# A change to a kernel

A Trainium2 kernel in raw Bass. Each change is traced through the code before it is run; then its result is given, and at the end why.

## The inputs

From the reference program:

~~~python
D_MODEL = 1024
BATCH = 1
SEQ = 1024
DEPTH = 2
DEC_BATCH = 8
DEC_SEQ = 8
PAST_LEN = 8192
PAGE_SIZE = 128
EPS = 1e-6
A_HEADS = 4
A_DK = 128
A_DV = 128
A_CONV = 4
A_CHUNK = 64
B_HEADS = 8
B_N = 64
B_LORA_W = 64
B_LORA_A = 64
B_GN_EPS = 64e-5
B_DECAY_SCALE = math.exp(-0.5)
C_HEADS = 8
C_DQK = 64
C_DV = 128
C_CHUNK = 64
C_GATE_CAP = 15.0
A_KEY = A_HEADS * A_DK
A_VAL = A_HEADS * A_DV
A_QKV = 2 * A_KEY + A_VAL
B_W = B_HEADS * B_N
C_QK = C_HEADS * C_DQK
C_V = C_HEADS * C_DV
A_COLS = A_QKV + A_VAL + 2 * A_HEADS
B_COLS = 4 * B_W + B_LORA_W + B_LORA_A
P0 = A_COLS + B_COLS
MIX0 = A_VAL + B_W
P1 = 2 * C_QK + 3 * C_V + 2 * C_HEADS
MIX1 = C_V
kernel_name = 'hybrid_gdn_rwkv7_mlstm_decode_step'
_drawn_inputs = setup_inputs
def setup_inputs(seed: int = 0) -> dict:
    key = jax.random.key(seed)
    ks = jax.random.split(key, 32)
    f32 = jnp.float32
    nrm = lambda i, shape, scale: scale * jax.random.normal(ks[i], shape, f32)
    dt = jnp.exp(jax.random.uniform(ks[14], (A_HEADS,), f32, math.log(1e-3), math.log(1e-1)))
    return {
        'x_prompt': nrm(0, (BATCH, SEQ, D_MODEL), 1.0),
        'x_sample': nrm(1, (DEC_BATCH, DEC_SEQ, D_MODEL), 1.0),
        'state_gdn_conv': nrm(2, (DEC_BATCH, A_CONV - 1, A_QKV), 1.0),
        'state_gdn': nrm(3, (DEC_BATCH, A_HEADS, A_DK, A_DV), 0.5),
        'state_rwkv_shift': nrm(4, (DEC_BATCH, D_MODEL), 1.0),
        'state_rwkv': nrm(5, (DEC_BATCH, B_HEADS, B_N, B_N), 0.3),
        'state_mlstm_c': nrm(6, (DEC_BATCH, C_HEADS, C_DQK, C_DV), 0.3),
        'state_mlstm_n': nrm(7, (DEC_BATCH, C_HEADS, C_DQK), 0.3),
        'state_mlstm_m': nrm(8, (DEC_BATCH, C_HEADS), 0.5),
        'norm0_w': 1.0 + nrm(9, (D_MODEL,), 0.02),
        'w_in0': nrm(10, (D_MODEL, P0), D_MODEL ** -0.5),
        'w_out0': nrm(11, (MIX0, D_MODEL), MIX0 ** -0.5),
        'gdn_conv_w': nrm(12, (A_CONV, A_QKV), A_CONV ** -0.5),
        'gdn_a_log': jnp.log(jax.random.uniform(ks[13], (A_HEADS,), f32, 1.0, 16.0)),
        'gdn_dt_bias': dt + jnp.log(-jnp.expm1(-dt)),
        'gdn_norm_w': 1.0 + nrm(15, (A_DV,), 0.02),
        'rwkv_mu': jax.random.uniform(ks[16], (B_COLS,), f32, 0.0, 1.0),
        'rwkv_w0': nrm(17, (B_W,), 0.5),
        'rwkv_w2': nrm(18, (B_LORA_W, B_W), 0.5 * B_LORA_W ** -0.5),
        'rwkv_a0': nrm(19, (B_W,), 0.1),
        'rwkv_a2': nrm(20, (B_LORA_A, B_W), 0.5 * B_LORA_A ** -0.5),
        'rwkv_k_k': 0.85 + nrm(21, (B_W,), 0.05),
        'rwkv_k_a': 1.0 + nrm(22, (B_W,), 0.05),
        'rwkv_r_k': nrm(23, (B_HEADS, B_N), 0.1),
        'rwkv_ln_w': 1.0 + nrm(24, (B_W,), 0.02),
        'rwkv_ln_b': nrm(25, (B_W,), 0.01),
        'norm1_w': 1.0 + nrm(26, (D_MODEL,), 0.02),
        'w_in1': nrm(27, (D_MODEL, P1), D_MODEL ** -0.5),
        'w_out1': nrm(28, (MIX1, D_MODEL), MIX1 ** -0.5),
        'mlstm_b_i': nrm(29, (C_HEADS,), 0.1),
        'mlstm_b_f': jnp.linspace(3.0, 6.0, C_HEADS, dtype=f32) + nrm(30, (C_HEADS,), 0.1),
        'norm_f_w': 1.0 + nrm(31, (D_MODEL,), 0.02),
    }
def setup_inputs(seed=0):
    import zlib
    import numpy as np
    out = dict(_drawn_inputs(seed))
    spreads = {}
    factors = {}
    for name, (base, spread) in spreads.items():
        noise = np.random.default_rng([zlib.crc32(name.encode()), seed]).standard_normal(out[name].shape)
        drawn = base * np.exp(spread * noise) if base else spread * noise
        out[name] = __import__('jax').numpy.asarray(drawn.astype(out[name].dtype))
    for name, factor in factors.items():
        out[name] = (out[name] * factor).astype(out[name].dtype)
    return out
~~~

## The kernel

This version passes the check below. Parts that the changes do not touch are left out, as marked.

~~~python
import math
from contextlib import ExitStack
import concourse.bass as bass
from concourse import mybir
F32 = mybir.dt.float32
F32R = mybir.dt.float32r
ALU = mybir.AluOpType
ACT = mybir.ActivationFunctionType
AX_X = mybir.AxisListType.X
P = 128
D = 1024
KT = D // P
SEQ = 1024
TILES = SEQ // P
DB, DS = 8, 8
SR = DB * DS
TOK = SEQ + SR
XC = TOK + DB
XW = (TILES + 1) * P
# ... lines 20 to 28 left out
CH, CQK, CV = 8, 64, 128
CAP = 15.0
# ... lines 31 to 33 left out
THIRDS = ((0, 364), (364, 364), (728, TOK - 728))
# ... lines 35 to 58 left out
def products(pe, out, w, x, first, last):
    pe.matmul(out, w[0], x[0], start=first, stop=False)
    pe.matmul(out, w[0], x[1], start=False, stop=False)
    return pe.matmul(out, w[1], x[0], start=False, stop=last)
# ... lines 63 to 65 left out
def phase_norm(nc, K, x_prompt, x_sample, shift, norm_w, p_shift, s_shift, w_in0, conv_w, conv_state, a_log, dt_bias):
    with ExitStack() as ctx:
        sb = lambda n, s: ctx.enter_context(nc.sbuf_tensor(n, s, F32))
        ev = Events(nc, ctx, "n_")
# ... lines 70 to 75 left out
        w_in, ssq, mean, rstd, norm, turned, high, low, shifts, consts, tmp, prev_rows, next_in = [ev(n) for n in (
# ... lines 77 to 79 left out
        with nc.Block() as block:
            @block.sync
            def _(sp):
# ... lines 83 to 103 left out
            def _(pool):
# ... lines 105 to 154 left out
            def _(act):
# ... lines 156 to 174 left out
            def _(dve):
# ... lines 176 to 208 left out
            def _(pe):
# ... lines 210 to 227 left out
def w_block(w, col, n):
    return w.rearrange("(kt p) c -> p kt c", p=P)[:, :, bass.ds(col, n)]
# ... lines 230 to 234 left out
def phase_gdn_in(nc, K, w_in, S, p_conv, s_conv, lora):
    with ExitStack() as ctx:
        sb = lambda n, s: ctx.enter_context(nc.sbuf_tensor("a_" + n, s, F32))
        sem = Events(nc, ctx, "a_")
        W, WP, wg, gp, rows = K.W, K.WP, K.wg, K.gp, K.rows
        parts = lambda n, s: [ctx.enter_context(nc.sbuf_tensor(f"a_{n}{h}", s, F32R)) for h in "hl"]
        wgp = ctx.enter_context(nc.sbuf_tensor("a_wgp", [P, KT, 4 * AH], F32R))
        gT = sb("gt", [4 * AH, XW])
        both = sb("both", [4 * AH, 2 * AH])
# ... lines 244 to 259 left out
        bank = K.bank
        w_ld = [sem(f"w_ld{m}") for m in range(4)]
        proj = [sem(f"proj{m}") for m in range(4)]
        evac = [sem(f"evac{m}") for m in range(3)]
# ... lines 264 to 272 left out
        high = [sem(f"high{m}") for m in range(4)]
        low = [sem(f"low{m}") for m in range(4)]
        z_t, z_kept, z_last = sem("z_t"), sem("z_kept"), sem("z_last")
        g_high, g_low, g_rows = sem("g_high"), sem("g_low"), sem("g_rows")
        next_p = sem("next_p")
        halo, tailed, tails_t, tails_kept, tails_out, par, pre_t, pre_k, gates, gate_a, gate_v, padded, dseq, pseq = [sem(n) for n in (
# ... lines 279 to 284 left out
        with nc.Block() as block:
            @block.sync
            def _(sp):
# ... lines 288 to 293 left out
                def load(m, j):
                    sp.wait_ge(low[m], j + 1)
                    alone(sp, K)
                    last = isinstance(j, int) and j == AH - 1
                    at = ACOLS + (4 if m == 0 else m) * BW if last else m * AKEY + (j + 1) * P
                    sp.dma_start(W[m][:, :, :], w_block(w_in, at, P)).then_inc(w_ld[m], 16)
# ... lines 300 to 331 left out
            def _(pool):
# ... lines 333 to 373 left out
            def _(act):
# ... lines 375 to 430 left out
                def body(j, more):
# ... lines 432 to 456 left out
                    for m in range(2):
                        act.wait_ge(logn[m], 3 * (j + 1))
                        act.activation(T[m][:, :], T[m][:, :], ACT.Exp, scale=-0.5,
                                       bias=-0.5 * math.log(P) if m == 0 else 0.0).then_inc(rs[m], 1)
# ... lines 461 to 469 left out
            def _(dve):
# ... lines 471 to 535 left out
            def _(pe):
# ... lines 537 to 642 left out
def phase_rwkv_in(nc, K, w_in, w2, a2, S):
    with ExitStack() as ctx:
        sb = lambda n, s: ctx.enter_context(nc.sbuf_tensor("b_" + n, s, F32))
        sem = Events(nc, ctx, "b_")
        W, WP, lora, par_rows, mu_rows = K.W, K.WP, K.lora, K.par_rows[64:84, :], K.par_rows[96:113, :]
        U = [sb(f"u{m}", [P, 1 + SEQ]) for m in range(4)]
        US = [sb(f"us{m}", [P, DB, 1 + DS]) for m in range(4)]
        X = [sb(f"x{m}", [P, TOK]) for m in range(4)]
# ... lines 651 to 655 left out
        bank = K.bank
        w_ld = [sem(f"w_ld{m}") for m in range(4)]
        proj = [sem(f"proj{m}") for m in range(4)]
        evac = [sem(f"evac{m}") for m in range(4)]
# ... lines 660 to 662 left out
        high = [sem(f"high{m}") for m in range(4)]
# ... lines 664 to 675 left out
        with nc.Block() as block:
            @block.sync
            def _(sp):
# ... lines 679 to 701 left out
            def _(pool):
# ... lines 703 to 720 left out
            def _(act):
# ... lines 722 to 745 left out
                def body(j, more):
# ... lines 747 to 770 left out
                    for g, (c, n) in enumerate(GROUPS):
                        src = bank[6 + g][:, 0:n] if g < 2 else bank[2][:, SUM:SUM + n]
                        act.activation(E3[:, c:c + n], src, ACT.Ln, bias=EPS).then_inc(ssq_free, 1)
                    act.wait_ge(ssq_free, 3 * (j + 1))
                    act.activation(E3[:, :], E3[:, :], ACT.Exp, scale=-0.5).then_inc(rs, 1)
                    act.wait_ge(gc, j + 1)
                    act.activation(E1[:, :], G[:, :], ACT.Exp).then_inc(expo, 1)
                    act.wait_ge(gsub, j + 1)
                    act.wait_ge(stored[1], 16 * j)
                    act.activation(E2[:, :], lw[:, :], ACT.Exp).then_inc(expo, 1)
                    act.wait_ge(kk_ready, j + 1)
                    act.activation(E3[:, :], G[:, :], ACT.Exp, scale=-1.0).then_inc(expo, 1)
                    act.activation(K.rw_in[:, bass.ds(j, 1), :], K.rw_mid[:, bass.ds(j, 1), :], ACT.Exp).then_inc(ends, 1)
                    act.activation(K.rw_out[:, bass.ds(j, 1), 0:TILES], G[:, P - 1:SEQ:P], ACT.Exp).then_inc(ends, 1)
                    act.activation(K.rw_out[:, bass.ds(j, 1), TILES:TILES + DB], G[:, SEQ + DS - 1:TOK:DS], ACT.Exp).then_inc(ends, 1)
# ... lines 786 to 789 left out
                act.activation(E1[:, :], X[3][:, :], ACT.Tanh, scale=0.5).then_inc(gt, 1)
            @block.vector
            def _(dve):
# ... lines 793 to 804 left out
                def blend(m, dst, col, n):
                    dve.wait_ge(evac[m], n)
# ... lines 807 to 820 left out
                def body(j, more):
# ... lines 822 to 834 left out
                    dve.tensor_tensor(lw[:, :], G[:, :], lw[:, :], ALU.subtract).then_inc(gsub, 1)
# ... lines 836 to 858 left out
                    dve.tensor_tensor(X[0][:, :], X[0][:, :], E1[:, :], ALU.mult).then_inc(outs[0], 1)
# ... lines 860 to 867 left out
                    dve.tensor_tensor(X[1][:, :], X[1][:, :], E3[:, :], ALU.mult).then_inc(outs[3], 1)
# ... lines 869 to 879 left out
            def _(pe):
                pe.transpose(bank[7][:, 0:17], mu_rows, K.ident[96:113, 96:113]).then_inc(turned, 1)
                pe.transpose(bank[6][:, 32:52], par_rows, K.ident[64:84, 64:84]).then_inc(turned, 1)
                def project(m, k, before_last, before_second=None):
                    b0 = 3 * (m % 2)
                    if not isinstance(k, int) or k > 0:
                        pe.wait_ge(high[m], k)
                        pe.wait_ge(low[m], k)
                    for g, (c, n) in enumerate(THIRDS):
                        if isinstance(k, int) and k == 1 and m == 0:
                            pe.wait_ge(evac[0], g + 1)
# ... lines 891 to 900 left out
                def gate(half, j):
# ... lines 902 to 905 left out
                    mm.then_inc(gate_mm, 1)
# ... lines 907 to 912 left out
                def squares(i):
                    pe.wait_ge(sq, i + 1)
                    pe.wait_ge(gate_t, 6 * i + 6)
                    pe.wait_ge(evac[2], 3 * i + 3)
# ... lines 917 to 922 left out
                def body(j, more):
# ... lines 924 to 931 left out
                    pe.wait_ge(evac[2], 3 * j)
                    project(0, j + 1, read_squares, (lambda: squares(j - 1)) if later else None)
                    pe.wait_ge(ssq_free, 3 * j)
                    if later:
                        pe.wait_ge(evac[1], 3 * j)
                        pe.wait_ge(lora_in, 32 * j)
                    else:
                        pe.wait_ge(lo_a, 1)
                        pe.wait_ge(par_kept, 2)
                        pe.wait_ge(evac[1], 3)
# ... lines 942 to 944 left out
                    pe.wait_ge(evac[0], 3 * j + 6)
# ... lines 946 to 949 left out
                    pe.wait_ge(evac[1], 3 * j + 3)
# ... lines 951 to 957 left out
                pe.wait_ge(evac[1], 3 * NP)
                project(3, 0, read_a, lambda: squares(NP - 1))
                pe.wait_ge(evac[2], 3 * NP)
# ... lines 961 to 966 stand in the diff
INV_OPS = 17
def phase_mix0(nc, K, rows, w_out, norm_w, gdn_norm, ln_w, ln_b, x_prompt, x_sample, gdn0, rwkv0, S,
               p_gdn, p_rwkv, s_gdn, s_rwkv):
    with ExitStack() as ctx:
        sb = lambda n, s: ctx.enter_context(nc.sbuf_tensor("c_" + n, s, F32))
        ev = Events(nc, ctx, "c_")
        bank = K.bank
# ... lines 974 to 983 left out
        SCs = [sb(f"sc{b}", [P, UNITS, 4, P]) for b in range(2)]
# ... lines 985 to 1025 left out
        def sync_program(sp, part):
# ... lines 1027 to 1050 left out
            def load_x(c, T):
                x = x_prompt[0, c:c + T, :] if T == P else x_sample.rearrange("b t d -> (b t) d")
                sp.dma_start(XR[0:T, :], x).then_inc(ev("ld_x"), 16)
            def gather(i, quads):
                n = i + 1
                sp.wait_ge(ev("nt"), n)
                sp.wait_ge(ev("sc"), 8 * n)
# ... lines 1058 to 1093 left out
            sp.wait_ge(ev("g_st"), 48)
            load_gates(0, P)
            for t, v in ((nw, norm_w), (gnw, gdn_norm), (lnw, ln_w), (lnb, ln_b)):
# ... lines 1097 to 1103 stand in the diff
                sp.wait_ge(ev("z5"), n)
                load_qk(t * P, size(t))
# ... lines 1106 to 1111 stand in the diff
                    sp.wait_ge(ev("stored"), 16 * (i - 1))
                    load_x((i - 1) * P, P)
                    keep_xn(i - 2, P)
# ... lines 1115 to 1243 left out
        def act_program(act, part):
# ... lines 1245 to 1259 left out
            def gates(t, T):
                n = t + 1
                act.wait_ge(ev("gcol_mm"), n)
                act.activation(g[0:T, :], bank[at(1, t)][0:T, 0:AH], ACT.Copy).then_inc(ev("g"), 1)
                act.wait_ge(ev("wr"), t)
                act.activation(eg[0:T, :], bank[at(1, t)][0:T, 0:AH], ACT.Exp).then_inc(ev("eg"), 1)
                act.wait_ge(ev("dm"), n)
                act.activation(dec[0:T, :, 0:T], dec[0:T, :, 0:T], ACT.Exp).then_inc(ev("dec"), 1)
                act.wait_ge(ev("qg"), t)
                act.activation(eGB[:, :, 0:T], v4(at(0, t), P, T), ACT.Exp).then_inc(ev("egb"), 1)
                act.wait_ge(ev("state_a"), max(t - 1, 0))
                act.activation(ege[t % 2][:, :], v4(at(0, t), P, T)[:, :, T - 1], ACT.Exp).then_inc(ev("ege"), 1)
# ... lines 1272 to 1277 left out
            def values(t, T):
# ... lines 1279 to 1281 left out
                act.activation(Br[0:T, :], bank[4][0:T, :], ACT.Copy, scale=-1.0).then_inc(ev("br"), 1)
# ... lines 1283 to 1290 left out
                act.activation(Gr[0:T, :], bank[7][0:T, :], ACT.Copy, scale=0.5).then_inc(ev("gr"), 1)
# ... lines 1292 to 1317 left out
            def column(q):
                n, b, c, w = third(q)
                x, u, col = GX[n % 2], GU[n % 2], slice(13 + n, 14 + n)
                act.wait_ge(ev("g_mm"), q)
                if n == 2:
                    act.wait_ge(ev("g_st"), 16)
                w = min(w, SEQ - c)
                act.activation(x[:, c:c + w], bank[b][:, 0:w], ACT.Copy, scale=K.omus[:, col])
                ins = act.activation(u[:, 1 + c:1 + c + w], bank[b][:, 0:w], ACT.Copy, scale=K.mus[:, col])
                if q % 3 == 2:
                    new = bank[b][:, w:w + SR].rearrange("p (b t) -> p b t", b=DB)
                    act.activation(sample(x), new, ACT.Copy, scale=K.omus[:, col])
                    act.wait_ge(ev("g_col"), q)
                    act.activation(sample(u, 1)[:, :, 1:DS], new[:, :, 0:DS - 1], ACT.Copy, scale=K.mus[:, col])
                    ins = act.activation(sample(u, 1)[:, :, 0], bank[b][:, w + SR:w + SR + DB], ACT.Copy, scale=K.mus[:, col])
                ins.then_inc(ev("g_col"), 1)
# ... lines 1334 to 1424 left out
        def dve_program(dve, part):
# ... lines 1426 to 1624 left out
            def gate_mix(n):
                dve.wait_ge(ev("g_col"), 3 * n + 3)
# ... lines 1627 to 1774 left out
            dve.tensor_tensor(OR[0:SR, AKEY:D], OR[0:SR, AKEY:D], gw[0:SR, :], ALU.mult).then_inc(ev("ob2"), 1)
# ... lines 1776 to 1795 left out
        def pe_program(pe, part):
            def end_rows(f, T, banks):
                pe.wait_ge(ev("oa"), f + 1)
                pe.wait_ge(ev("ob"), f + 1)
                for c in range(KT):
                    mm = pe.transpose(v4(banks[c // 4], P, T)[:, c % 4, :], OR[0:T, c * P:(c + 1) * P], K.ident[0:T, 0:T])
                mm.then_inc(ev("ot_mm"), 1)
# ... lines 1803 to 1809 stand in the diff
                                   start=(kt == 0), stop=(kt == KT - 1))
                if kts[-1] == KT - 1:
                    mm.then_inc(ev("prj"), 1)
            def end_norm(f, T):
                pe.wait_ge(ev("xn1"), f + 1)
                for c in range(KT):
                    mm = pe.transpose(v4(c // 4, P, T)[:, c % 4, :], xn[0:T, c * P:(c + 1) * P], K.ident[0:T, 0:T])
                mm.then_inc(ev("nt_mm"), 1)
            def gates(t, T):
                caus = K.causal if T == P else K.causal_s
                pe.wait_ge(ev("xk"), max(t - 2, 0))
                if t == 1:
                    pe.wait_ge(ev("gr"), 1)
                for h in range(AH):
                    mm = pe.matmul(v4(at(0, t), P, T)[:, h, :], K.logd[0:T, t, h:h + 1].broadcast_to([T, P]), caus[0:T, 0:T], start=True, stop=True)
                mm.then_inc(ev("gB"), 1)
                pe.matmul(bank[at(1, t)][0:T, 0:AH], caus[0:T, 0:T], K.logd[0:T, t, :], start=True, stop=True).then_inc(ev("gcol_mm"), 1)
# ... lines 1827 to 1834 left out
            def score(t, T, h):
# ... lines 1836 to 1840 left out
                if h in (2, 3) or t == 0 and h > 3:
                    pe.wait_ge(ev("sc"), 8 * t + h - 1)
# ... lines 1843 to 1859 left out
            def rows_a(t, T):
                pe.wait_ge(ev("ld_v"), 16 * (t + 1))
                pe.wait_ge(ev("sc"), 8 * t + 8)
# ... lines 1863 to 1866 left out
            def rows_b(t, T):
                pe.wait_ge(ev("state_a"), t)
                pe.wait_ge(ev("tt1"), t)
                for j in range(NP):
                    pe.transpose(v4(4, T)[:, j, :], RB[:, 0, j, 0:T], K.ident[:, :])
                    mm = pe.transpose(v4(5, T)[:, j, :], RB[:, 1, j, 0:T], K.ident[:, :])
                mm.then_inc(ev("rows_b"), 1)
            def rows_vg(t, T):
# ... lines 1875 to 1881 left out
                for j in range(NP):
                    mm = pe.transpose(v4(6, T)[:, j, :], VG[:, 0, j, 0:T], K.ident[:, :])
                    if t:
                        mm = pe.transpose(v4(7, T)[:, j, :], VG[:, 1, j, 0:T], K.ident[:, :])
                mm.then_inc(ev("rows_vg"), 1)
            def rows_g():
                pe.wait_ge(ev("ld_gg"), 16)
# ... lines 1889 to 1902 stand in the diff
                pe.wait_ge(ev("ld_x5"), 16 * n)
                pe.wait_ge(ev("vr_b"), n)
# ... lines 1905 to 1992 left out
            def out_rest(i):
                sc = SCs[i % 2]
# ... lines 1995 to 1997 left out
                for h in range(BH):
                    c = slice(64 * h, 64 * h + 64)
                    pe.matmul(bank[7][:, c], sc[:, AH + h, 2, :], Vr[:, c], start=False, stop=False, skip_group_check=True)
                    mm = pe.matmul(bank[7][:, c], sc[:, AH + h, 0, :], SA[:, c], start=False, stop=(h == BH - 1), skip_group_check=True)
                mm.then_inc(ev("out_b"), 1)
            def update(i):
# ... lines 2004 to 2006 left out
                pe.wait_ge(ev("sc"), 8 * (n + 1) - 4)
# ... lines 2008 to 2010 left out
                for j in range(NP):
                    c = slice(j * P, (j + 1) * P)
# ... lines 2013 to 2016 left out
            if part == 0:
                pe.wait_ge(ev("init"), 4)
                pe.sem_inc(ev("g_mm"), 2)
                gate_column(3)
# ... lines 2021 to 2035 stand in the diff
                join4_y(i)
                ks(i)
# ... lines 2038 to 2052 left out
                gates(t, T)
# ... lines 2054 to 2060 left out
                if i >= 1:
                    pe.wait_ge(ev("sc"), 8 * t + 6)
                    end_rows(i - 1, P, (0, 1))
                rows_a(t, T)
# ... lines 2065 to 2071 stand in the diff
            pe.wait_ge(ev("krr"), TILES + 1)
            for j in range(NP):
                mm = pe.transpose(v4(4)[:, j, :], Tt[:, j, :], K.ident[:, :])
# ... lines 2075 to 2081 left out
            def over_pairs(k, banks, last):
                j = k % 4
                c = slice(64 * j, 64 * j + 64)
                pe.wait_ge(ev("q1"), k + 1)
                for b in range(DB):
                    for e, r in enumerate((lo, hi)):
# ... lines 2088 to 2116 left out
            def update_b(p):
# ... lines 2118 to 2120 left out
                _, sa, v = PICK[p % 2]
# ... lines 2122 to 2128 left out
            sc = SCs[TILES % 2]
# ... lines 2130 to 2186 left out
        with nc.Block() as block:
            @block.sync
            def _(sp):
                sync_program(sp, 0)
            @block.gpsimd
            def _(pool):
                pool_program(pool, 0)
            @block.scalar
            def _(act):
                act_program(act, 0)
            @block.vector
            def _(dve):
                dve_program(dve, 0)
            @block.tensor
            def _(pe):
# ... lines 2202 to 2206 left out
        wo = sb("wo", [P, KT, D])
# ... lines 2208 to 2243 left out
        PICK = [(Wr, RH, sqb),
                (XF[:, 0:4, :], *(XF[:, u:u + 4, :].rearrange("p h c -> p (h c)") for u in (4, 8)))]
        with nc.Block() as block:
            @block.sync
            def _(sp):
                sync_program(sp, 1)
            @block.gpsimd
            def _(pool):
                pool_program(pool, 1)
            @block.scalar
            def _(act):
                act_program(act, 1)
            @block.vector
            def _(dve):
                dve_program(dve, 1)
            @block.tensor
            def _(pe):
# ... lines 2261 to 2264 left out
BLK = 256
GF = 32
# ... lines 2267 to 2274 left out
def phase_mlstm_in(nc, K, first, w_in, b_i, b_f, m0, S, p_m, s_m):
    with ExitStack() as ctx:
        sb = lambda n, s: ctx.enter_context(nc.sbuf_tensor("e_" + n, s, F32))
        parts = lambda n, s: [ctx.enter_context(nc.sbuf_tensor(f"e_{n}{h}", s, F32R)) for h in "hl"]
        ev = Events(nc, ctx, "e_")
        X = parts("x", [P, KT, XW])
        xs = sb("xs", [P, 2, TOK])
        W = [K.front[:, b * KT * BLK:(b + 1) * KT * BLK].rearrange("p (k c) -> p k c", k=KT) for b in range(2)]
        WP = [parts(f"wp{b}", [P, KT, BLK]) for b in range(2)]
        Dm, PM, QL, qe, KW, VA = mixer_views(K)
        wg = sb("wg", [P, KT, GF + CH])
        wgp = parts("wgp", [P, KT, GF + CH])
        QB = [sb(f"qb{t}", [P, TOK]) for t in range(2)]
        VB, GO = [t.rearrange("p (n c) -> p n c", c=BLK) for t in (K.vb, K.go)]
        XS = [xs[:, 0, :], xs[:, 1, :], *(t[:, n * TOK:(n + 1) * TOK] for t in (K.vb, K.go) for n in range(2)), QB[0], QB[1]]
        T2 = sb("t2", [P, 2, 2, BLK])
        bias = sb("bias", [CH, 2])
        li, lf, bc_, m = [sb(n, [CH, TOK]) for n in ("li", "lf", "b", "m")]
        pad = sb("pad", [CH, 2, DB, DS + 1])
# ... lines 2294 to 2296 left out
        bank = [ctx.enter_context(nc.psum_tensor(f"e_bank{i}", [P, 512], F32)) for i in range(8)]
# ... lines 2298 to 2300 left out
        QK_BLOCKS, ROUNDS = 4, CH * CV // BLK // 2
# ... lines 2302 to 2305 left out
        def two(b, c):
            return bank[b][0:c[2], 0:c[1] * BLK].rearrange("p (n c) -> p n c", c=BLK)
        def column(k):
            if k < QK_BLOCKS:
                return k * BLK
            k -= QK_BLOCKS
            return 2 * QKC + (k % 3) * VC + (k // 3) * BLK
        BLOCKS = QK_BLOCKS + 6 * ROUNDS
        def done_at(k, i):
            return 6 * k + i + 1 if k < QK_BLOCKS else 6 * QK_BLOCKS + 5 * (k - QK_BLOCKS) + i + 1
        def last_of(k):
# ... lines 2317 to 2323 stand in the diff
        def read(eng, k, i):
            b, n = free_at(k, i)
            eng.wait_ge(ev(f"free{b}"), n)
        LAST = BLOCKS - 1
        def v4(b):
            return bank[b][:, :].rearrange("p (h c) -> p h c", h=4)
        with nc.Block() as block:
            @block.sync
            def _(sp):
                def load(k):
                    sp.wait_ge(ev(f"low{k % 2}"), k // 2)
# ... lines 2335 to 2348 stand in the diff
                load(1)
                for k in range(QK_BLOCKS):
                    load(k + 2)
                    for t in range(2):
                        read(sp, k, 3 * t + 2)
                        r = (k % 2) * BLK + t * P
# ... lines 2355 to 2358 left out
                def store(c, dram, t, done):
                    sp.dma_start(dram[0:SEQ, c * BLK:c * BLK + BLK].rearrange("(n p) c -> p n c", p=P), t[:, 0:TILES, :]).then_inc(done, 16)
                    sp.dma_start(dram[SEQ:TOK, c * BLK:c * BLK + BLK], t[0:SR, TILES, :]).then_inc(done, 16)
                for c in range(2 * ROUNDS):
                    for q in range(3):
                        k = QK_BLOCKS + 3 * c + q + 2
                        if k < BLOCKS:
                            load(k)
                        if q == 0:
                            read(sp, QK_BLOCKS + 3 * c, 4)
                            store(c, S.v, VB, ev("out_v"))
                    if c == 2 * ROUNDS - 1:
                        for n, k in (("out_q0", QK_BLOCKS), ("out_q1", QK_BLOCKS), ("out_v", 4 * ROUNDS), ("out_m", 2)):
                            sp.wait_ge(ev(n), 16 * k)
                        sp.dma_start(VA[:, :, 0:CV], S.v[0:P, :].rearrange("t (h v) -> t h v", h=CH)).then_inc(first("ld_v"), 16)
                        sp.wait_ge(ev("low1"), BLOCKS // 2)
                        for m_ in range(2):
                            sp.dma_start(QL[:, m_, :, :], S.ql[m_].rearrange("(j p) t -> p j t", p=P)[:, :, 0:P]).then_inc(first("ld_q"), 16)
                        sp.wait_ge(ev("out_g"), 32 * c)
                    sp.wait_ge(ev("gated"), 5 * (c + 1))
                    store(c, S.g, GO, ev("out_g") if c < 2 * ROUNDS - 1 else first("g_out"))
# ... lines 2380 to 2385 stand in the diff
                done.start(0)
                done(pool.memset(K.sel[:, :, :], 1.0))
                done(pool.affine_select(out=K.sel[:, :, :], in_=K.sel[:, :, :], compare_op=ALU.is_equal, fill=0.0, base=0,
                                        pattern=[[-1, CH], [0, P]], channel_multiplier=1))
                done(pool.memset(K.sel2[:, :, :], 1.0))
                done(pool.affine_select(out=K.sel2[:, :, :].rearrange("g j (u c) -> g (j u) c", u=2),
                                        in_=K.sel2[:, :, :].rearrange("g j (u c) -> g (j u) c", u=2),
# ... lines 2393 to 2401 stand in the diff
                                       ).then_inc(ev(f"low{b}"), 1)
                pool.wait_ge(ev("out_v"), 64 * ROUNDS)
                pool.memset(VA[:, :, CV:VA1], 1.0).then_inc(first("va1"), 1)
            @block.scalar
            def _(act):
                def high(k):
                    if k < BLOCKS:
                        b = k % 2
                        act.wait_ge(ev(f"ld_w{b}"), 16 * (k // 2 + 1))
                        act.wait_ge(ev(f"low{b}"), k // 2)
# ... lines 2412 to 2434 stand in the diff
                        act.wait_ge(ev(f"out_q{t}"), 16 * k)
                        for g, (c, n) in enumerate(THIRDS):
                            i = 3 * t + g
# ... lines 2438 to 2444 stand in the diff
                for r, n in ((P, slice(0, TILES)), (SR, slice(TILES, NB))):
                    ins = act.activation(K.em[0:r, n, :], cols(6, r, n), ACT.Exp, scale=-1.0)
                ins.then_inc(ev("free6"), 1)
                for c in range(2 * ROUNDS):
                    for q in range(3):
                        k = QK_BLOCKS + 3 * c + q
                        high(k + 1)
                        for i, at in enumerate(PAIRS):
                            b = PLACES[k % 2][i]
                            r, n = at[2], slice(at[0], at[0] + at[1])
                            act.wait_ge(ev("bank_full"), done_at(k, i))
                            if q == 0:
                                if i == 0:
                                    act.wait_ge(ev("out_v"), 32 * c)
                                act.activation(VB[0:r, n, :], two(b, at), ACT.Copy).then_inc(ev(f"free{b}"), 1)
                            elif q == 1:
                                if i == 0:
                                    act.wait_ge(ev("out_g"), 32 * c)
                                act.activation(GO[0:r, n, :], two(b, at), ACT.Tanh, scale=0.5).then_inc(ev(f"free{b}"), 1)
                            else:
# ... lines 2465 to 2467 left out
                                act.activation(T2[0:r, z % 2, 0:at[1], :], two(b, at), ACT.Tanh, scale=0.5).then_inc(ev("tz"), 1)
                                if k == LAST and i == 1:
                                    act.wait_ge(first("dmin"), 1)
                                    act.activation(Dm[:, :, :], Dm[:, :, :], ACT.Exp).then_inc(first("dexp"), 1)
            @block.vector
            def _(dve):
                for kt in range(KT):
                    dve.wait_ge(ev("x_high"), kt + 1)
                    dve.tensor_tensor(X[1][:, kt, 0:TOK], XS[kt][:, :], X[0][:, kt, 0:TOK].bitcast(F32), ALU.subtract).then_inc(ev("x_low"), 1)
                dve.wait_ge(ev("ld_b"), 48)
                dve.tensor_scalar(bias[:, :], bias[:, :], 1.0 / CAP, None, ALU.mult).then_inc(ev("bias"), 1)
                done = Seq(ev("dseq"), dve, 14)
                done.start(0)
                dve.wait_ge(ev("gate_e"), 2)
# ... lines 2482 to 2507 left out
                def first_decays():
                    dve.wait_ge(first("ub"), 1)
                    dve.wait_ge(ev("free7"), 1)
                    dve.wait_ge(ev("low0"), BLOCKS // 2)
# ... lines 2512 to 2515 left out
                def first_rest():
# ... lines 2517 to 2521 left out
                    dve.wait_ge(ev("low1"), BLOCKS // 2)
# ... lines 2523 to 2529 left out
                for c in range(2 * ROUNDS):
                    k = QK_BLOCKS + 3 * c + 2
                    for i, at in enumerate(PAIRS):
# ... lines 2533 to 2537 left out
                        r, n = at[2], slice(at[0], at[0] + at[1])
                        t2 = T2[0:r, z % 2, 0:at[1], :]
                        dve.wait_ge(ev("tz"), z + 1)
                        dve.scalar_tensor_tensor(out=t2, in0=t2, scalar=1.0, in1=two(b, at), op0=ALU.add, op1=ALU.mult).then_inc(ev(f"free{b}"), 1)
                        read(dve, k, i)
                        read(dve, k - 1, i)
                        dve.scalar_tensor_tensor(out=GO[0:r, n, :], in0=GO[0:r, n, :], scalar=1.0, in1=t2,
# ... lines 2545 to 2561 stand in the diff
                    for t in range(2):
                        for g, (c, n) in enumerate(THIRDS):
                            i = 3 * t + g
                            pe.wait_ge(ev(f"free{i}"), k + (1 if i < 3 else 0))
                            for kt in range(KT):
# ... lines 2567 to 2572 stand in the diff
                        r = P if n < TILES else SR
                        mm = pe.transpose(bank[b][0:r, 8 * n:8 * n + 8], src[:, n * P:n * P + r], K.ident[0:CH, 0:CH])
                    mm.then_inc(ev("turned"), 1)
                def first_steps(i):
# ... lines 2577 to 2582 left out
                    if i == 2:
# ... lines 2584 to 2586 left out
                        for h in range(CH):
                            r = slice(64 * (h % 2), 64 * (h % 2) + 64)
# ... lines 2589 to 2600 left out
                def round_of(g, closing):
                    for p in range(6):
                        b = p % 2
                        n = QK_BLOCKS // 2 + p // 2 + 1
                        pe.wait_ge(ev(f"high{b}"), 3 * g + n)
                        pe.wait_ge(ev(f"low{b}"), 3 * g + n)
                        for i, at in enumerate(PAIRS):
# ... lines 2608 to 2611 left out
                            pe.wait_ge(ev(f"free{o}"), PER[o] * g + BEFORE[o] + used)
# ... lines 2613 to 2617 left out
                            mm.then_inc(ev("bank_full"), 1)
# ... lines 2619 to 2621 left out
def phase_mix1(nc, K, first, w_out, norm_w, c0, n0, S, y_p, y_s, p_c, p_n, s_c, s_n):
    with ExitStack() as ctx:
        sb = lambda n, s: ctx.enter_context(nc.sbuf_tensor("f_" + n, s, F32))
        ev = first
# ... lines 2626 to 2629 left out
        parts = lambda n, s: [ctx.enter_context(nc.sbuf_tensor(f"f_{n}{h}", s, F32R)) for h in "hl"]
        wo = parts("wo", [P, KT, D])
# ... lines 2632 to 2645 left out
        bank = [ctx.enter_context(nc.psum_tensor(f"f_bank{i}", [P, 512], F32)) for i in range(8)]
# ... lines 2647 to 2661 left out
        with nc.Block() as block:
            @block.sync
            def _(sp):
# ... lines 2665 to 2673 left out
                def load_x(t):
                    sp.dma_start(XR[t % 2][0:size(t), :], S.x1[t * P:t * P + size(t), :]).then_inc(ev(f"ld_x{t % 2}"), 16)
                def load_wo(kts):
                    for kt in kts:
                        sp.dma_start(ws[:, kt, :], w_out[kt * P:(kt + 1) * P, :]).then_inc(ev(f"ld_wo{kt}"), 16)
# ... lines 2679 to 2727 left out
            def _(pool):
                pool.memset(C[:, :, :], 0.0).then_inc(ev("init"), 1)
                for kt in range(KT):
                    pool.wait_ge(ev("wo_high"), kt + 1)
                    pool.tensor_tensor(wo[1][:, kt, :], ws[:, kt, :], wo[0][:, kt, :].bitcast(F32), ALU.subtract).then_inc(ev("wo_low"), 1)
# ... lines 2733 to 2738 left out
            def _(act):
                def decays(t, T):
                    act.wait_ge(ev("dmin"), t + 1)
                    act.activation(Dm[0:T, :, 0:T], Dm[0:T, :, 0:T], ACT.Exp).then_inc(ev("dexp"), 1)
                def sums(i, T):
                    act.wait_ge(ev("num"), i + 1)
                    act.wait_ge(ev("rden"), i)
                    for b in (6, 7, 3, 4):
                        hs, _, dn = split(b, T)
# ... lines 2748 to 2791 left out
            def _(dve):
# ... lines 2793 to 2860 left out
                def divide(i, T):
# ... lines 2862 to 2871 left out
                    for b in (6, 7, 3, 4):
                        hs, nm, _ = split(b, T)
# ... lines 2874 to 2937 left out
            def _(pe):
# ... lines 2939 to 2988 left out
                def numerators(i, T):
# ... lines 2990 to 2995 left out
                    half = [slice(0, 64), slice(64, P)]
# ... lines 2997 to 3073 left out
    K, S = Scope(), Scope()
    dram = lambda name, shape: nc.dram_tensor("scratch_" + name, shape, F32, kind="Internal").ap()
    S.qkv, S.z, S.rw = dram("qkv", [3, AKEY, TOK]), dram("z", [TOK, AKEY]), dram("rw", [6, BW, TOK])
    S.x1, S.xnT = dram("x1", [TOK, D]), dram("xnT", [P, KT, TOK])
    S.nd, S.xd = dram("nd", [UNITS * 4 * 1056]), dram("xd", [UNITS * P * 32])
    S.ql, S.v, S.g = dram("ql", [2, CH * CQK, TOK]), dram("v", [TOK, D]), dram("g", [TOK, D])
# ... lines 3080 to 3084 left out
        K.idle = {n: kept.enter_context(nc.semaphore("idle_" + n)) for n in ("SP", "Pool", "PE", "DVE", "Activation")}
# ... lines 3086 to 3133 left out
~~~

## The check

Each version is built for the chip and then run in the instruction-level simulator with its race detector on. The run must end, and the outputs must be finite and agree with the reference within bounds. A version can fail by a data race, a semaphore race, a deadlock, NaN or inf, wrong values, a read of memory that it has not written, or a refusal by the build. The simulator fills memory that was never written with NaN and refuses most reads of bytes that still belong to an earlier tile.

## Change 1, to the kernel above

~~~diff
--- before.py
+++ after.py
@@ -961,6 +961,8 @@
                 pe.wait_ge(ssq_free, 3 * NP)
                 bonus(NP - 1)
                 project(0, NP + 1, read_last)
+                for _ in range(9):
+                    pe.matmul(bank[3][:, 0:P], K.ident[:, :], K.causal[:, :], start=True, stop=True)
 UNITS = AH + BH
 SUB = 16
 LANES = UNITS * P // SUB
@@ -1097,7 +1099,10 @@
                 sp.dma_start(t[:, :], as_row(v)).then_inc(ev("ld_par"), 16)
             load_z(0, P)
             load_x(0, P)
-            sp.dma_start(wo[:, :, :], w_block(w_out, 0, D)).then_inc(ev("ld_wo"), 16)
+            def load_wo(half):
+                k = slice(4 * half, 4 * half + 4)
+                sp.dma_start(wo[:, k, :], w_block(w_out, 0, D)[:, k, :]).then_inc(ev("ld_wo"), 16)
+            load_wo(0)
             for i in range(TILES):
                 n, t = i + 1, i + 1
                 sp.wait_ge(ev("rhs_a"), n)
@@ -1106,6 +1111,7 @@
                 if i == 0:
                     sp.wait_ge(ev("rows_g"), 1)
                     load_gates(P, P)
+                    load_wo(1)
                 if i >= 2:
                     keep_x1(i - 2, P)
                     sp.wait_ge(ev("xn1"), i - 1)
@@ -1803,7 +1809,7 @@
             def end_project(f, T, c, kts=range(KT)):
                 if c == 0 and kts[0] == 0:
                     if f == 0:
-                        pe.wait_ge(ev("ld_wo"), 16)
+                        pe.wait_ge(ev("ld_wo"), 32)
                     pe.wait_ge(ev("ot"), f + 1)
                 for kt in kts:
                     mm = pe.matmul(bank[c][0:T, :], OT[:, kt, 0:T], wo[:, kt, 512 * c:512 * c + 512],
@@ -1889,14 +1895,18 @@
                 for j in range(NP):
                     mm = pe.transpose(v4(0)[:, j, :], VG[:, 1, j, :], K.ident[:, :])
                 mm.then_inc(ev("rows_g"), 1)
-            def gate_column(q):
+            def warm(b, n):
+                for _ in range(n):
+                    pe.matmul(bank[b][:, 0:P], K.ident[:, :], K.causal[:, :], start=True, stop=True)
+            def gate_column(q, kts=range(KT)):
                 n, b, c, w = third(q)
-                if q >= 4:
+                if q >= 4 and kts[0] == 0:
                     pe.wait_ge(ev("g_col"), q - 3)
-                for kt in range(KT):
+                for kt in kts:
                     x = K.xh[:, kt, c:c + w], K.xl[:, kt, c:c + w]
                     mm = products(pe, bank[b][:, 0:w], [p[:, kt, :] for p in K.WP[n]], x, kt == 0, kt == KT - 1)
-                mm.then_inc(ev("g_mm"), 1)
+                if kts[-1] == KT - 1:
+                    mm.then_inc(ev("g_mm"), 1)
             N = lambda i, u: SCs[i % 2][:, u, 1, :]
             def join4_y(i):
                 n = i + 1
@@ -2021,15 +2031,21 @@
                 gates(0, P)
                 keys_keys(0, P)
                 gate_column(4)
+                pe.wait_ge(ev("g_col"), 2)
+                warm(1, 8)
                 for h in range(BH):
                     score(0, P, h)
-                for q in range(5, 8):
+                    gate_column(5, (h,))
+                for q in range(6, 8):
                     gate_column(q)
                 rows_a(0, P)
                 gate_column(8)
                 rows_b(0, P)
                 rows_vg(0, P)
+                pe.wait_ge(ev("g_col"), 6)
+                warm(1, 16)
                 return
+            warm(1, 6)
             for i in range(TILES):
                 t = i + 1
                 T = size(t)
@@ -2065,7 +2081,12 @@
                 if i >= 1:
                     end_project(i - 1, P, 0)
                 rows_b(t, T)
+                if i == 0:
+                    pe.wait_ge(ev("sc"), 8 * t + 6)
+                    warm(0, 18)
                 rows_vg(t, T)
+                if i == 0:
+                    warm(1, 8)
                 if i >= 1:
                     end_project(i - 1, P, 1)
             pe.wait_ge(ev("state_b"), TILES)
@@ -2317,7 +2338,7 @@
             return done_at(k, 5 if k < QK_BLOCKS else 4)
         def free_at(k, i):
             if k < QK_BLOCKS:
-                return i, k + 1 + (1 if i < 3 else 0)
+                return i, k + 1 + (1 if i < 3 and k else 0)
             g, p = divmod(k - QK_BLOCKS, 6)
             b = PLACES[k % 2][i]
             return b, BEFORE[b] + PER[b] * g + (p if b in (2, 3) else p // 2) + 1
@@ -2335,14 +2356,18 @@
                     sp.dma_start(W[k % 2][:, :, :], w_block(w_in, column(k), BLK)).then_inc(ev(f"ld_w{k % 2}"), 16)
                 def load_x(kt):
                     sp.dma_start(XS[kt][:, :], S.xnT[:, kt, :]).then_inc(ev(f"ld_x{kt}"), 16)
+                def load_first(half, done):
+                    sp.dma_start(W[0][:, 4 * half:4 * half + 4, :], w_block(w_in, column(0), BLK)[:, 4 * half:4 * half + 4, :]).then_inc(done, 16)
                 load_x(0)
+                load_first(0, ev("ld_first"))
+                load_x(1)
+                load_x(2)
+                load_first(1, ev("ld_w0"))
+                for kt in range(3, KT):
+                    load_x(kt)
                 sp.wait_ge(ev("pad"), 1)
                 sp.dma_start(wg[:, :, 0:CH], w_block(w_in, IG, CH)).then_inc(ev("ld_g"), 16)
                 sp.dma_start(wg[:, :, GF:GF + CH], w_block(w_in, IG + CH, CH)).then_inc(ev("ld_g"), 16)
-                for kt in range(1, KT):
-                    load_x(kt)
-                    if kt == 3:
-                        load(0)
                 sp.dma_start(bias[:, 0:1], b_i.rearrange("(h a) -> h a", a=1)).then_inc(ev("ld_b"), 16)
                 sp.dma_start(bias[:, 1:2], b_f.rearrange("(h a) -> h a", a=1)).then_inc(ev("ld_b"), 16)
                 sp.dma_start(m0t[:, :], m0.rearrange("b h -> h b"), allow_slow_non_contiguous=True).then_inc(ev("ld_b"), 16)
@@ -2380,6 +2405,13 @@
             @block.gpsimd
             def _(pool):
                 pool.memset(wg[:, :, :], 0.0).then_inc(ev("pad"), 1)
+                for q in range(4):
+                    kts = slice(2 * q, 2 * q + 2)
+                    pool.wait_ge(ev("first_high") if q < 3 else ev("high0"), q + 1 if q < 3 else 1)
+                    pool.tensor_tensor(WP[0][1][:, kts, :], W[0][:, kts, :], WP[0][0][:, kts, :].bitcast(F32), ALU.subtract
+                                       ).then_inc(ev("first_low") if q < 3 else ev("low0"), 1)
+                pool.wait_ge(ev("g_high"), 1)
+                pool.tensor_tensor(wgp[1][:, :, :], wg[:, :, :], wgp[0][:, :, :].bitcast(F32), ALU.subtract).then_inc(ev("g_low"), 1)
                 for x in X:
                     pool.memset(x[:, :, TOK:XW].bitcast(F32), 0.0).then_inc(ev("pad"), 1)
                 done = Seq(ev("pseq"), pool, 4)
@@ -2393,9 +2425,7 @@
                                         compare_op=ALU.is_equal, fill=0.0, base=0,
                                         pattern=[[-1, CH], [0, 64]], channel_multiplier=1))
                 done.end()
-                pool.wait_ge(ev("g_high"), 1)
-                pool.tensor_tensor(wgp[1][:, :, :], wg[:, :, :], wgp[0][:, :, :].bitcast(F32), ALU.subtract).then_inc(ev("g_low"), 1)
-                for k in range(BLOCKS):
+                for k in range(1, BLOCKS):
                     b = k % 2
                     pool.wait_ge(ev(f"high{b}"), k // 2 + 1)
                     pool.tensor_tensor(WP[b][1][:, :, :], W[b][:, :, :], WP[b][0][:, :, :].bitcast(F32), ALU.subtract
@@ -2412,23 +2442,29 @@
                         if k >= 2:
                             act.wait_ge(ev("bank_full"), last_of(k - 2))
                         act.activation(WP[b][0][:, :, :], W[b][:, :, :], ACT.Copy).then_inc(ev(f"high{b}"), 1)
+                for kt in range(KT):
+                    if kt % 2 == 0:
+                        if kt == 0:
+                            act.wait_ge(ev("ld_first"), 16)
+                        if kt == 4:
+                            act.wait_ge(ev("ld_w0"), 16)
+                        act.activation(WP[0][0][:, kt:kt + 2, :], W[0][:, kt:kt + 2, :], ACT.Copy
+                                       ).then_inc(ev("first_high") if kt < 6 else ev("high0"), 1)
+                    act.wait_ge(ev(f"ld_x{kt}"), 16)
+                    act.activation(X[0][:, kt, 0:TOK], XS[kt][:, :], ACT.Copy).then_inc(ev("x_high"), 1)
                 act.wait_ge(ev("ld_g"), 32)
                 act.activation(wgp[0][:, :, :], wg[:, :, :], ACT.Copy).then_inc(ev("g_high"), 1)
-                for kt in range(KT):
-                    act.wait_ge(ev(f"ld_x{kt}"), 16)
-                    act.activation(X[0][:, kt, 0:TOK], XS[kt][:, :], ACT.Copy).then_inc(ev("x_high"), 1)
-                    if kt == 3:
-                        high(0)
-                act.wait_ge(ev("bias"), 1)
-                for g, (c, n) in enumerate(THIRDS):
-                    act.wait_ge(ev("gate_mm"), g + 1)
-                    act.activation(li[:, c:c + n], bank[g][0:CH, 0:n], ACT.Tanh, scale=1.0 / CAP, bias=bias[:, 0:1])
-                    act.activation(lf[:, c:c + n], bank[g][GF:GF + CH, 0:n], ACT.Tanh, scale=1.0 / CAP,
-                                   bias=bias[:, 1:2]).then_inc(ev(f"free{g}"), 1)
-                act.wait_ge(ev("free2"), 1)
-                act.activation(lf[:, :], lf[:, :], ACT.Exp, scale=-CAP).then_inc(ev("gate_e"), 1)
-                act.wait_ge(ev("gate_e"), 1)
-                act.activation(lf[:, :], lf[:, :], ACT.Ln, bias=1.0).then_inc(ev("gate_e"), 1)
+                def gates():
+                    act.wait_ge(ev("bias"), 1)
+                    for g, (c, n) in enumerate(THIRDS):
+                        act.wait_ge(ev("gate_mm"), g + 1)
+                        act.activation(li[:, c:c + n], bank[g][0:CH, 0:n], ACT.Tanh, scale=1.0 / CAP, bias=bias[:, 0:1])
+                        act.activation(lf[:, c:c + n], bank[g][GF:GF + CH, 0:n], ACT.Tanh, scale=1.0 / CAP,
+                                       bias=bias[:, 1:2]).then_inc(ev(f"free{g}"), 1)
+                    act.wait_ge(ev("free2"), 2)
+                    act.activation(lf[:, :], lf[:, :], ACT.Exp, scale=-CAP).then_inc(ev("gate_e"), 1)
+                    act.wait_ge(ev("gate_e"), 1)
+                    act.activation(lf[:, :], lf[:, :], ACT.Ln, bias=1.0).then_inc(ev("gate_e"), 1)
                 for k in range(QK_BLOCKS):
                     high(k + 1)
                     for t in range(2):
@@ -2438,7 +2474,9 @@
                             act.wait_ge(ev("bank_full"), done_at(k, i))
                             act.activation(QB[t][:, c:c + n], bank[i][:, 0:n], ACT.Copy,
                                            scale=CQK ** -0.5 if k < 2 else 1.0).then_inc(ev(f"free{i}"), 1)
-                    if k == 1:
+                    if k == 0:
+                        gates()
+                    if k == 2:
                         act.wait_ge(ev("e_log"), 2)
                         act.activation(K.e[:, :], K.e[:, :], ACT.Exp).then_inc(ev("e_kept"), 1)
                 act.wait_ge(ev("turned"), 1)
@@ -2545,17 +2583,25 @@
                                                  op0=ALU.add, op1=ALU.mult).then_inc(ev("gated"), 1)
             @block.tensor
             def _(pe):
+                for kt in range(KT):
+                    if kt % 2 == 0:
+                        pe.wait_ge(ev("first_low") if kt < 6 else ev("low0"), kt // 2 + 1 if kt < 6 else 1)
+                    pe.wait_ge(ev("x_low"), kt + 1)
+                    for t in range(2):
+                        for g, (c, n) in enumerate(THIRDS):
+                            mm = products(pe, bank[3 * t + g][:, 0:n], [x[:, kt, t * P:(t + 1) * P] for x in WP[0]],
+                                          [x[:, kt, c:c + n] for x in X], kt == 0, kt == KT - 1)
+                            if kt == KT - 1:
+                                mm.then_inc(ev("bank_full"), 1)
                 pe.wait_ge(ev("g_high"), 1)
                 pe.wait_ge(ev("g_low"), 1)
-                for kt in range(KT):
-                    pe.wait_ge(ev("x_low"), kt + 1)
-                    for g, (c, n) in enumerate(THIRDS):
+                for g, (c, n) in enumerate(THIRDS):
+                    pe.wait_ge(ev(f"free{g}"), 1)
+                    for kt in range(KT):
                         mm = products(pe, bank[g][0:GF + CH, 0:n], (wgp[0][:, kt, :], wgp[1][:, kt, :]),
                                       (X[0][:, kt, c:c + n], X[1][:, kt, c:c + n]), kt == 0, kt == KT - 1)
-                        if kt == KT - 1:
-                            mm.then_inc(ev("gate_mm"), 1)
-                pe.wait_ge(ev("pad"), 3)
-                for k in range(QK_BLOCKS):
+                    mm.then_inc(ev("gate_mm"), 1)
+                for k in range(1, QK_BLOCKS):
                     b = k % 2
                     pe.wait_ge(ev(f"high{b}"), k // 2 + 1)
                     pe.wait_ge(ev(f"low{b}"), k // 2 + 1)
@@ -2567,6 +2613,7 @@
                                 w = [x[:, kt, t * P:(t + 1) * P] for x in WP[b]]
                                 mm = products(pe, bank[i][:, 0:n], w, [x[:, kt, c:c + n] for x in X], kt == 0, kt == KT - 1)
                             mm.then_inc(ev("bank_full"), 1)
+                pe.wait_ge(ev("pad"), 3)
                 pe.wait_ge(ev("w"), 1)
                 for src, b in ((m, 6), (li, 7)):
                     for n in range(NB):
~~~

### Trace

1. Hunks in the diff's order.
- Rwkv tail: nine matmuls into `bank[3][:, 0:P]`, reading `K.ident` and `K.causal`.
- Mix0 sync: the `wo` load becomes two halves on `ld_wo`, the second at i == 0 after `rows_g`.
- `end_project`: wait 16 becomes 32.
- New `warm(b, n)`; `gate_column` takes `kts`.
- Part 0: wait `g_col` 2, warm bank 1, column 5 interleaved with the scores, then wait `g_col` 6 and warm bank 1 again.
- Part 1: warm bank 1 at the start; at i == 0, wait `sc` and warm bank 0, then bank 1.
- Mlstm `free_at`: k = 0 no longer has the extra one.
- Mlstm sync: W[0] arrives in halves on `ld_first` and `ld_w0`, with x loads reordered.
- Mlstm pool: block 0 split in four on `first_high`/`first_low`; `g_low` moves ahead of the X pads and selectors.
- Mlstm scalar: block 0 split in four, gate activations after block 0, `e_kept` moved to k == 2.
- Mlstm tensor: block 0 first with kt outermost, gates second, `pad` wait moved later.

2. Mlstm W[0] counts. Half 0 fills kt 0..3 and raises `ld_first` to 16; half 1 fills kt 4..7 and raises `ld_w0` to 16. ScalarE at kt=0 waits `ld_first` and converts 0:2; kt=2 converts 2:4; kt=4 waits `ld_w0` and converts 4:6; kt=6 converts 6:8 and raises `high0` to 1. `first_high` ends at 3. Pool q=0,1,2 waits 1,2,3, and q=3 waits `high0` 1, on slices 0:2, 2:4, 4:6, 6:8. TensorE waits `first_low` 1,2,3 at kt 0,2,4 and `low0` 1 at kt 6. Every slice has its writer before it.

3. Can load(2) overwrite W[0] early? It waits `low0` ≥ 1, raised by pool q=3 after `high0`. The earlier ScalarE reads precede kt=6 in a strict FIFO. Each Q7 core takes its share of the pool instructions in order, and completion needs all eight, so q=3 done means q=0..2 done. `high(2)` then waits `ld_w0` 32 (16+16), `low0` 1 and `bank_full` 6; only one load is ever in flight on that semaphore. Block 1 is unchanged.

4. Free counts for banks 0..2. Block 0 gives 1, gates give 2, block 1 gives 3, and block 3 gives 5. Gates on TensorE wait `free{g}` ≥ 1, so block 0 is evacuated. Block 1 waits `k + 1` = 2, gates read. `free_at(0,2)` is 1, `free_at(1,2)` is 3, `free_at(3,2)` is 5: all match. Banks 3..5 are 1,2,3,4 as before. The Exp on `lf` waits `free2` ≥ 2, which only the gate activation can supply, since block 1's evacuation follows in ScalarE order. The total entering the rounds is the old one, so `BEFORE` keeps its meaning.

5. Do the staging views survive? `XS[6]`, `XS[7]` are `QB[0]`, `QB[1]`. ScalarE first writes `QB[0]` after `bank_full` ≥ 1, raised at kt=7 after TensorE passed `x_low` 8, so VectorE has finished all staging reads. Order of `bank_full` at kt=7 is i=0..5, as `done_at(0,i)` expects. The six groups open at once lie in six different banks, each with one start, so no `has_written` clearing crosses groups. 364 fp32 fits one bank.

6. Cycles in mlstm? Sync issues W[0] and all x before waiting on `pad` 1, pool's first instruction. Pool waits `high0`, then `g_high`; ScalarE reaches `g_high` after x_high 8 and `ld_g` 32. TensorE gates need `g_low`, already past. ScalarE issues high(1), evacuates block 0, then waits `bias` and `gate_mm`; TensorE meets `gate_mm` with only block 0's free counts. VectorE raises `bias` after `ld_b`. `e_log` at k == 2 follows `gate_e` 2 from k == 0. No loop appears in the printed lines; VectorE's middle is left out.

7. The moved `pad` 3 wait: blocks 1..3 read columns only up to TOK, while the pads are TOK:XW; the rounds come after the wait. Selectors are now written after `low0` = 1 but before `low1` = 1, and TensorE waits `low1` ≥ 1 at k=1, ahead of every round.

8. `wo` halves. Slices 0:4 and 4:8 are disjoint. `end_project(0, ...)` is first called at i=1 and waits 32, the sum of both DMAs, so neither partial count can pass. Sync's second half follows a wait on `rows_g` that was already there. Hidden users of `wo` are not visible; the printed consumer is this one.

9. `gate_column(5, (h,))`. h=0 waits `g_col` 2 and starts; h=7 stops and raises `g_mm` once. The count is 2 by `sem_inc`, then 3,4,5 for columns 3,4,5, and `column(5)` waits 5. Columns 6..8 give 6..8. The kts are monotone, and interleaving leaves the group intact if scores avoid its bank.

10. Which bank is column 5's? Column q waits `g_col` q-3, that is columns 0..q-4 read, so q reuses the bank of q-4; column 1 came from `project(0, NP + 1)`, whose thirds fill banks 0,1,2, so column 5 takes bank 1. `g_col` ≥ 2 means column 1 is read, so `warm(1, 8)` is safe. The scores likely do not write bank 1; the lines that choose their banks are left out. The wait itself now precedes the scores: would ScalarE need a score before `column(1)`? `column(1)` needs only `g_mm` 1; its place in ScalarE's queue is left out.

11. `warm(1, 16)` after `g_col` 6: column 5 is read. `rows_b` uses 4,5; `rows_vg(0)` uses 6; rows_a ran in the old order with column 5 possibly unread, so it is not in bank 1. `warm(1, 6)` follows on the same engine with no new reader.

12. Part 1, i=0, t=1. `warm(0, 18)` follows `sc` ≥ 14. At i ≥ 1 `end_rows(i - 1, P, (0, 1))` writes both banks after exactly `sc` ≥ 8t+6, and `end_project` writes 0 just before `rows_b` and 1 at the second warm position. So scores 6 and 7 are elsewhere. One thing peculiar to i=0 is `rows_g` in `v4(0)`: `gates(1)` waits `gr` ≥ 1. Its reader line is left out, but scores already reuse bank 0 there. The old wait chain covers it.

13. Rwkv tail, bank 3. `project(3, 0, ...)` has b0 = 3, so thirds are in 3,4,5, read by ScalarE under `evac[3]`. Does TensorE know that bank 3 was read before the nine matmuls? Printed waits are `evac[2]` 3·NP, `ssq_free` 3·NP, `bonus`, then a whole `project(0, NP + 1, read_last)`. Bodies of `project`, `bonus` and `read_last`, and ScalarE's tail order, are left out. `squares(NP - 1)` runs inside project 3 and `ssq_free` follows on ScalarE; whether the bank 3 evacuation precedes is not shown. This stays open, with no printed conflict. `gate_column(3)` in the next phase comes after the block ends, and start=True overwrites.

14. `K.causal` in the rwkv phase: its writer is not printed. `phase_norm` has a `consts` semaphore and `K.ident` is already used in this phase, so it is plausibly written there. Both operands share start partition 0 and output is 128 columns.

15. Weighing. The mlstm recount, the riskiest logic, closes on `pe.wait_ge(ev(f"free{g}"), 1)` and `free_at`. The riskiest new access is the rwkv write of bank 3, resting on unseen evacuation waits; a data race there is the leading alternative, ahead of a deadlock from the earlier `g_col` wait. The forecast is a pass.

Verdict before the run: it passes the check (chance of passing: 77 in 100).

### Result

The version failed with a data race.

~~~text
PsumBankConflict: PSUM bank conflict (core 0): PE WRITE(k_bank3) and the earlier Activation READ(k_bank3) both use PSUM bank 3, partitions 0-31, and nothing orders them: the earlier instruction is Activation instruction #326 and engine PE is only synchronized with Activation instructions through #322.
Prior Instruction I-3288 : ACT Activation wait:S[b_proj3]>=1 out=[dt.float32@b_u3_set+1:[[1025, 128], [1, 364]]] in=[dt.float32@k_bank3_set:[[512, 128], [1, 364]], 0, 1, 0] func=ActivationFunctionType.Copy  update:S[b_evac3]++1
Current Instruction I-4509 :  PE Matmult out=[dt.float32@k_bank3_set:[[512, 128], [1, 128]]] in=[dt.float32@k_causal_set:[[128, 128], [1, 128]], dt.float32@k_ident_set:[[128, 128], [1, 128]]] start_tensor_calc=True stop_tensor_calc=True tile_size=(128, 128) tile_position=(0, 0) 
~~~

## Trying a fix

Step 13 left this open: Activation #326 reads `bank[3]` for the first third and raises `evac[3]`, while PE is ordered only through #322. The new `range(9)` matmuls wait for no `evac[3]`; they need count 1 before their first write.

~~~diff
--- before.py
+++ after.py
@@ -962,4 +962,5 @@
                 bonus(NP - 1)
                 project(0, NP + 1, read_last)
+                pe.wait_ge(evac[3], 1)
                 for _ in range(9):
                     pe.matmul(bank[3][:, 0:P], K.ident[:, :], K.causal[:, :], start=True, stop=True)
~~~

The reported read waits `b_proj3` at 1 and itself raises `b_evac3`, so a wait for 1 should order the nine writes after it. Later thirds likely raise the same count in ScalarE order, after the counted increment. A deadlock is unlikely, since TensorE has already issued every real matmul of the phase. The main risk is a second conflict hidden behind this stop, in the banks the `warm` calls write or in the recounted mlstm phase. Chance of passing: 77 in 100.

The patched version passed the check.

The run confirms that a wait for `evac[3]` at 1 orders the first third's read of bank 3 before the nine matmuls, and no second fault shows. The run was in the simulator, not on a chip. The patch cures the fault, keeps every warm-up matmul, and makes those nine wait only for that read. The remark on how later thirds count rests on left-out lines. The other hunks passed together; none was tested alone.

## Why change 1 failed

The deciding rule is the one on the Trainium skill's PSUM page: accesses by two engines to one bank and quadrant need a semaphore between them. A wait on the reader's own count supplies it, since the increment sits on the reading instruction.

Before the change, nothing printed in this phase's TensorE tail wrote bank 3 after `project(3, 0, ...)`; `project(0, NP + 1, read_last)` fills banks 0 to 2.

On a chip (not run) a write overtaking the Copy would corrupt `b_u3` or raise `PSUM_COLLISION`. How likely that timing is, no run shows.

The trace in hindsight. Step 13 asked the right question about `pe.matmul(bank[3][:, 0:P], ...)`, listed the waits on `evac[2]` and `ssq_free` and the call of `bonus`, and then left it open, "with no printed conflict". The printed `b0 = 3 * (m % 2)` puts projection 3 in banks 3 to 5 and projection 0 in banks 0 to 2, so the intervening `project(0, NP + 1, read_last)` had no reason of its own to wait for bank 3's reader. A new write to a bank with no printed wait on that bank's reader should have been ranked as the likely failure, and step 15 instead forecast a pass. Step 12's conclusion held, since the patched version keeps `warm(0, 18)` and passes, but its ground was thin: for the `rows_g` reader of bank 0 it cited `gr` ≥ 1, whose reader line is left out, and reuse by the passing code.

To carry over. When a write is added into a PSUM bank, warm-up matmuls included, name the last instruction on each other engine that reads or writes that bank in the same quadrants. Require that the new write is ordered after it, by a wait on its own count or by a wait already passed that implies it, such as one on a later compute instruction of the same in-order engine, or by an all-engine barrier between them. A wait on another bank's evacuation that may come earlier, or intervening matmuls elsewhere, do not by themselves give that order.
